# A change to a kernel

A Trainium2 kernel in raw Bass. Each change is traced through the code before it is run; then its result is given, and at the end why.

## The inputs

From the reference program:

~~~python
D_MODEL = 2048
BATCH = 1
SEQ = 256
DEPTH = 1
CHUNK = 64
Q_BLOCK = 128
HEAD_DIM = 128
D_MIX = D_MODEL
D_SB = D_MIX // 2
D_CH = D_MIX - D_SB
N_HEADS_SB = D_SB // HEAD_DIM
N_HEADS_CH = D_CH // HEAD_DIM
LEFT_CHUNKS = 8
BAND = LEFT_CHUNKS + 1
REL_CLIP = 256
N_REL = REL_CLIP + CHUNK
D_IN = 4 * D_SB + 4 * D_CH
NORM_EPS = 1e-6
NEG_BIG = -1e30
MLA_NOPE = 128
MLA_ROPE = 64
MLA_V = 128
MLA_HEADS = D_MODEL // MLA_V
MLA_Q_RANK = 768
MLA_KV_RANK = 512
MLA_QK = MLA_NOPE + MLA_ROPE
ROPE_THETA = 10000.0
SWA_HEAD_DIM = 64
SWA_HEADS = D_MODEL // SWA_HEAD_DIM
SWA_KV_HEADS = 4
SWA_GROUP = SWA_HEADS // SWA_KV_HEADS
WINDOW = 128
BLOCK = 128
REL_BUCKETS = 32
REL_MAX_DIST = 128
D_FF = 5632
CONV_WIDTH = 3
EPS = 1e-6
NEG = -1e30
MLA_IN = MLA_Q_RANK + MLA_KV_RANK + MLA_ROPE
SWA_Q = SWA_HEADS * SWA_HEAD_DIM
SWA_KV = SWA_KV_HEADS * SWA_HEAD_DIM
N_BRANCH = 2
IN_COLS = MLA_IN + SWA_Q + 2 * SWA_KV + N_BRANCH * D_MODEL
_drawn_inputs = setup_inputs
def setup_inputs(seed=0):
    out = dict(first_inputs(seed))
    for name, value in second_inputs(seed + 1).items():
        if name != "x":
            out[name + "_2"] = value
    return out
def setup_inputs(seed=0):
    import zlib
    import numpy as np
    out = dict(_drawn_inputs(seed))
    spreads = {}
    factors = {'norm_g': 6.122,
     'q_norm_g': 8.0,
     'k_norm_g': 8.0,
     'rel_bias': 8.0,
     'g_q_lat_2': 50.392,
     'g_kv_lat_2': 23.096,
     'sinks_2': 56.128,
     'conv_b_2': 200.0,
     'c_2': 3.509,
     'w_ada_2': 3.298,
     'b_ada_2': 8.0,
     'g_pre_mix_2': 8.0,
     'g_post_mix_2': 8.0,
     'w_in_2': 4.818,
     'w_uq_2': 5.144,
     'w_ukv_2': 4.839,
     'rel_bias_2': 44.38,
     'w_o_2': 4.82,
     'g_pre_ffn_2': 8.0,
     'g_post_ffn_2': 8.0,
     'w_up_2': 4.689,
     'conv_w_2': 4.679,
     'w_down_2': 4.686}
    for name, (base, spread) in spreads.items():
        noise = np.random.default_rng([zlib.crc32(name.encode()), seed]).standard_normal(out[name].shape)
        drawn = base * np.exp(spread * noise) if base else spread * noise
        out[name] = __import__('jax').numpy.asarray(drawn.astype(out[name].dtype))
    for name, factor in factors.items():
        out[name] = (out[name] * factor).astype(out[name].dtype)
    return out
~~~

## The kernel

This version passes the check below. Parts that the changes do not touch are left out, as marked.

~~~python
from contextlib import ExitStack, contextmanager
import numpy as np
import concourse.bass as bass
from concourse import mybir
F32 = mybir.dt.float32
F32R = mybir.dt.float32r
BF16 = mybir.dt.bfloat16
ALU = mybir.AluOpType
ACT = mybir.ActivationFunctionType
AX = mybir.AxisListType
ds = bass.ds
P = 128
SEQ = 256
ST = SEQ // P
D = 2048
KT = D // P
PANEL = 512
SLOTS = KT // 2
AHEAD = 3
RING = 4
EPS = 1e-6
NEG = -1e30
HD = 128
N_A = N_B = 8
CHUNK = 64
REL_CLIP = 256
N_REL = REL_CLIP + CHUNK
# ... lines 28 to 30 left out
SWA_H, SWA_G, SWA_D, WINDOW, BUCKETS = 32, 4, 64, 128, 32
BAND = 2 * WINDOW
FF = 5632
FT = FF // P
TOEP = 384
# ... lines 36 to 39 left out
SH1, SC1, GT1, SH2, SC2, GT2 = range(6)
class Tally:
    def __init__(self, eng, credits):
        self.eng, self.credits = eng, credits
# ... lines 44 to 47 left out
        if self.i is not None and key in self.stride:
# ... lines 49 to 52 left out
    def ready(self, sem, k=1):
        return self._next(("ready", sem.name), k) + self.credits.get(sem.name, 0)
    def free(self, sem, k=1):
        return self._next(("free", sem.name), k)
    def skip(self, sem, k=1, what="ready"):
        self._next((what, sem.name), k)
    @contextmanager
    def loop(self, n, **strides):
        keys = {}
        for name, k in strides.items():
            what, sem = name.split("_", 1)
            keys[(what, sem)] = k
        before = dict(self.count)
        with self.eng.Fori(0, n) as i:
            self.i, self.stride = i, keys
            yield i
            self.i = None
        for key in {*self.count, *keys}:
            moved = self.count.get(key, 0) - before.get(key, 0)
            if moved != keys.get(key, 0):
                raise ValueError(f"{key}: moved {moved}, stride {keys.get(key, 0)}")
            self.count[key] = before.get(key, 0) + n * moved
def block_kernel(nc, x, norm_g, w_in, q_norm_g, k_norm_g, rel_bias, w_out, c_2, w_ada_2, b_ada_2,
# ... lines 76 to 79 left out
    with ctx:
        def sb(name, shape, dt=F32):
            return ctx.enter_context(nc.sbuf_tensor(name, shape, dt))
        semaphores = {}
        credits = {"chunk_used": RING, "acc_free0": 1, "acc_free1": 1,
# ... lines 85 to 97 left out
        aT_hi, aT_lo = aT[:, :, 0, :], aT[:, :, 1, :]
# ... lines 99 to 104 left out
        X = rows(0, D)
        QKV_B = rows(0, 3 * N_B * HD)
        QKV_A = rows(6144, 3 * N_A * HD)
        ADA_1 = arena[:, 12288:12288 + 2 * D]
        ADA_SC2 = arena[:, 16384:16384 + D]
# ... lines 110 to 115 left out
        QS = rows(14336, SWA_H * SWA_D)
# ... lines 117 to 119 left out
        MIX = rows(4096, D)
        G_MIX = arena[:, 8192:8192 + D]
# ... lines 122 to 125 left out
        B_MIX = arena[:, 4096:4096 + D]
        ADA_GT1 = arena[:, 6144:6144 + D]
# ... lines 128 to 157 left out
        GATES = (rows(18432, PANEL), rows(12288, PANEL))
        squares = sb("squares", [P, 4 * ST])
# ... lines 160 to 162 left out
        PS = ctx.enter_context(nc.psum_tensor("PS", [P, 8, 512], F32))
        B_T, B_S0, B_S1, B_P, B_O = 2, 3, 4, 5, 7
        B_G = 6
# ... lines 166 to 176 left out
        win_dram = nc.dram_tensor("window_bias", (SWA_H, TOEP), F32, kind="Internal").ap()
# ... lines 178 to 181 left out
        acc_free = [sem("acc_free0"), sem("acc_free1")]
        gate_ready = sem("gate_ready")
        gates_used = sem("gates_used")
# ... lines 185 to 201 left out
        rows_ready = sem("rows_ready")
        rows_T = sem("rows_T")
        aT_hi_ready, aT_ready = sem("aT_hi_ready"), sem("aT_ready")
# ... lines 205 to 228 left out
        def give(eng, *names):
            for name in names:
                eng.nop().then_inc(semaphores[name], credits[name])
# ... lines 232 to 241 left out
        block = ctx.enter_context(nc.Block())
        PE_PANEL = dict(ready_lo_ready=8, free_acc_free0=1, free_acc_free1=1)
        LANDED = {f"ready_landed{r}": 16 for r in range(RING)}
        ACT_PANEL = dict(**{k: 2 * v for k, v in LANDED.items()}, free_chunk_used=8)
        DVE_PANEL = dict(ready_hi_ready=8)
# ... lines 247 to 252 stand in the diff
            return None if odd or who is None else (*who, j % 4)
        FINAL_ORDER = ((0, 0), (0, 1), (0, 2), (0, 3), (1, 0), (1, 2), (1, 1), (1, 3))
        BY_PE = ((1, 2), (1, 3))
        N_PANELS = 16 + 4 + 3 + 1 + 4 + 4 + 4 + 4
        UQ, N_UQ, N_UKV = 4 * (HD + ROPE), 4 * QT, 4 * VT
        @block.sync
        def _(sp):
            T = Tally(sp, credits)
            n_raw, n_ada, n_bias = [0], [0], [0]
            def load(src, first=False):
# ... lines 263 to 270 left out
                else:
                    dst = dst[:, 0:src.shape[1]]
                sp.dma_start(dst, src).then_inc(landed[m % RING], 16)
            def load_chunk(w, j, c0, first=False, width=PANEL):
                load(w[2 * P * j:2 * P * (j + 1), ds(c0, width)].rearrange("(k p) n -> p k n", p=P), first)
            def load_ada(row, c0):
                j = n_ada[0] % 2
# ... lines 278 to 301 stand in the diff
                sp.dma_start(X[:, :, a:b], x[0, :, a:b].rearrange("(s p) n -> p s n", p=P)).then_inc(x_landed[j], 16)
                if j < RING:
                    load_chunk(W_IN, j, C_B0, first=True)
            def g1_ada(kt0):
                def beside(i, slot):
                    if slot % 2 == 0:
                        load_ada(i * P + kt0 * P, (SH1, SC1)[slot // 4] * D + 1024 * (slot // 2 % 2))
                return beside
            def chunk_bias(h):
                b = n_bias[0] % 2
                n_bias[0] += 1
                sp.wait_ge(bias_used, T.free(bias_used))
                for q0 in (0, CHUNK):
                    first, end = 2 * P * b + CHUNK - q0, 2 * P * (b + 1)
                    src = bass.AP(rel_bias.tensor, h * N_REL, [[1, CHUNK], [1, end - first]])
                    sp.dma_start(bias[q0:q0 + CHUNK, first:end], src).then_inc(bias_landed[b], 16)
            def ada_and_bias(i, slot):
                if slot < 2:
                    chunk_bias(i * 2 + slot)
                g1_ada(6)(i, slot)
            def first_ada(slot):
                if slot in (0, 1, 3, 4):
                    load_ada(0, 1024 * (slot - slot // 3))
            panel(W_IN, C_B0, upto(W_IN, C_B0 + PANEL), first_ada)
            panels(5, W_IN, C_B0 + PANEL, upto(W_IN, 0), g1_ada(1), free_ada_done=4)
# ... lines 327 to 339 stand in the diff
            panel(W_IN2, PANEL, lambda j: load_chunk(W_IN2, j, 2 * PANEL, width=LAT - 2 * PANEL), lambda slot: sc2(1, slot))
            panel(W_IN2, 2 * PANEL, upto(W_IN2, C_KVS), lambda slot: sc2(2, slot), LAT - 2 * PANEL)
            def load_uq(j):
                load(w_uq_2[0, P * (j % QT):P * (j % QT + 1), UQ * (j // QT):UQ * (j // QT + 1)])
# ... lines 344 to 358 left out
            def load_up(j, c0):
                src = w_up_2[0, 4 * P * (j // 2):4 * P * (j // 2 + 1), ds(c0 + (j % 2) * FF, 2 * P)]
# ... lines 361 to 387 left out
            for k, (s, b) in enumerate(FINAL_ORDER):
                cols = slice(PANEL * b, PANEL * (b + 1))
# ... lines 390 to 393 left out
                sp.dma_start(out[0, s * P:(s + 1) * P, cols], X[:, s, cols]).then_inc(stored, 16)
            sp.wait_ge(stored, 16 * 4 * ST)
        @block.gpsimd
        def _(pool):
# ... lines 398 to 416 left out
            nc.gpsimd.memset(ADA_1, 0.0).then_inc(acc_zeroed, 1)
            for t, r, src, n in [(0, C_PREMIX, g_pre_mix_2, KT),
# ... lines 419 to 422 left out
                nc.gpsimd.dma_start(PARAM[r:r + n, t, :], src.rearrange("a (r n) -> (a r) n", n=P)).then_inc(par_landed, 16)
# ... lines 424 to 428 left out
            nc.gpsimd.memset(ADA_SC2, 0.0).then_inc(acc_zeroed, 1)
            pool.wait_ge(win_ready, 1)
            nc.gpsimd.dma_start(win_dram[:, 0:383], expanded).then_inc(win_stored, 16)
            def stage_sb(h):
                pool.wait_ge(sb_transposed, T.free(sb_transposed))
                nc.gpsimd.tensor_copy(stage[:, :, 0, :], QKV_A[:, :, ds(h * HD, HD)])
                nc.gpsimd.tensor_copy(stage[:, :, 1, :], QKV_A[:, :, ds(h * HD + N_A * HD, HD)])\
                    .then_inc(sb_staged, 1)
            pool.wait_ge(acc_free[1], credits["acc_free1"] + 9)
            pool.wait_ge(qk_transposed, credits["qk_transposed"] + N_B)
# ... lines 439 to 445 stand in the diff
            nc.gpsimd.memset(bias[:, 0:384], 0.0).then_inc(pool_step, 1)
            pool.wait_ge(pool_step, 15)
            select(bias[:, 0:P], ALU.is_ge, 0, 1, -1, NEG).then_inc(mask_ready, 1)
            select(bias[:, 2 * P:3 * P], ALU.is_ge, 0, 1, -1, NEG).then_inc(mask_ready, 1)
            def rope(dst, src, heads, done):
# ... lines 451 to 457 left out
                nc.gpsimd.tensor_tensor(dst[:, :, 0:w], src, cosT[:, :, 0:w], ALU.mult).then_inc(pool_step, 1)
# ... lines 459 to 467 left out
            pool.wait_ge(rows_ready, 4)
            for s in range(ST):
                nc.gpsimd.dma_start(x1_dram[s * P:(s + 1) * P, :], X[:, s, :]).then_inc(x_saved, 16)
            pool.wait_ge(rope_landed, 64)
            pool.wait_ge(acc_free[1], credits["acc_free1"] + 16 + 4 + 3)
# ... lines 473 to 482 left out
            def stage_mla(pair):
                pool.wait_ge(qk_transposed, T.free(qk_transposed))
# ... lines 485 to 490 left out
            pool.wait_ge(o_ready, credits["o_ready"] + N_B + MLA_H // 2)
            nc.gpsimd.memset(ADA_GT1, 0.0).then_inc(acc_zeroed, 1)
            def stage_swa(group, j):
                pool.wait_ge(qk_transposed, T.free(qk_transposed))
# ... lines 495 to 500 left out
            pool.wait_ge(acc_free[1], credits["acc_free1"] + 16 + 4 + 4 + 1)
            def window_bias(pair):
                b = pair % 2
                pool.wait_ge(bias_used, T.free(bias_used))
                src = bass.AP(win_dram.tensor, 2 * pair * TOEP, [[1, P], [TOEP, 2], [1, BAND]])
# ... lines 506 to 510 left out
            pool.wait_ge(s_read, credits["s_read"] + N_B + MLA_H)
# ... lines 512 to 533 left out
        def _(act):
            T = Tally(act, credits)
            n = [0]
            def split(width=PANEL):
                m = n[0]
                n[0] += 1
                act.wait_ge(landed[m % RING], T.ready(landed[m % RING], 16))
                act.wait_ge(chunk_used, T.free(chunk_used))
                nc.scalar.activation(part_of(w_hi, m, width), part_of(raw, m, width), ACT.Copy).then_inc(hi_ready, 1)
# ... lines 543 to 546 left out
            def square(src, total):
                width = src.shape[-1]
                dst = s_sb[:, :, :].rearrange("p a b -> p (a b)")[:, 0:width] if width <= Q_RANK else \
                    PS[:, B_S1:B_S1 + 2, :].rearrange("p b n -> p (b n)")[:, 0:width]
                nc.scalar.activation(dst, src, ACT.Square, accum_out=total).then_inc(act_step, 1)
                act.wait_ge(act_step, T.ready(act_step))
# ... lines 553 to 558 left out
            def columns_hi(j, dst, gain=None, shift=None, banks=B_T):
                act.wait_ge(rows_T, T.ready(rows_T))
                bank = PS[:, banks + j % 4, :]
                if gain is None:
                    last = nc.scalar.activation(dst[:, 2 * j:2 * j + 2, :], bank.rearrange("p (k t) -> p k t", k=2),
                                                ACT.Copy)
                else:
                    for k in range(2):
                        last = nc.scalar.activation(dst[:, 2 * j + k, :], bank[:, SEQ * k:SEQ * (k + 1)],
                                                    ACT.Identity, bias=shift(2 * j + k), scale=gain(2 * j + k))
                last.then_inc(aT_hi_ready, 1)
            def first_panel(*columns, out=None, **banks):
                for slot in range(SLOTS):
                    for j in COLUMNS[slot]:
                        columns_hi(j, *columns, **banks)
                    if out is not None and slot == SLOTS - 1:
                        out()
                    split()
# ... lines 577 to 645 left out
            def inv_x(s):
# ... lines 647 to 653 left out
            def gate(func, gates=GATES[1], row_scale=None):
                nc.scalar.activation(spare[:], zero_c[:], func).then_inc(act_step, 1)
                act.wait_ge(act_step, T.ready(act_step))
                act.wait_ge(gates_used, T.free(gates_used))
                for s in range(ST):
                    products(s)
                    nc.scalar.activation(gates[:, s, :], PS[:, s, :], func,
                                         scale=row_scale(s) if row_scale else 1.0).then_inc(acc_free[s], 1)
            SP_ = ACT_PANEL
# ... lines 663 to 708 left out
            GATED = dict(**SP_, ready_acc_ready=1, ready_chunk_used=8)
# ... lines 710 to 737 left out
            def panel(start=None, before=None, func=None, gates=GATES[1], ahead=0, more=0):
                for slot in range(SLOTS):
                    if slot >= ahead:
                        split()
                    if slot == SLOTS - 1 and func is not None:
                        gate(func, gates, inv_x if func == ACT.Silu else None)
                        for _ in range(more):
                            split()
# ... lines 746 to 762 stand in the diff
                    split()
                x1_squares(i + 1)
            act.nop().then_inc(var_ready, 1)
            T.skip(acc_ready, 4)
            T.skip(chunk_used, 4 * SLOTS)
# ... lines 768 to 775 left out
            for slot in range(SLOTS):
                if slot == SLOTS - 1:
                    for s in range(ST):
                        products(s)
                        nc.scalar.activation(KR[:, s, :], PS[:, s, LAT - 2 * PANEL - ROPE:LAT - 2 * PANEL], ACT.Copy)
                        nc.scalar.activation(LATR[:, s, 2 * PANEL:LAT], PS[:, s, 0:LAT - 2 * PANEL], ACT.Copy)\
                            .then_inc(acc_free[s], 1)
# ... lines 783 to 795 left out
            for g in range(4):
                for k in range(QT):
# ... lines 798 to 806 left out
                    if g == 0 and k < 4:
                        part, s = divmod(k, ST)
                        act.wait_ge(acc_free[s], 1 + 16 + 4 + 3)
# ... lines 810 to 830 left out
            panel(("mla", 0))
            with T.loop(3, **SP_, **PAIRS) as i:
                panel(("mla", i + 1), ("mla", i))
            T.skip(acc_ready, 4)
            T.skip(chunk_used, 4 * SLOTS)
            panel(("swa", 0), ("mla", 3), ACT.Sigmoid)
# ... lines 837 to 853 stand in the diff
                mix_squares(p)
                split()
            def x2_square(j):
                s, half = j // 2, j % 2
                act.wait_ge(x2_ready, j + 1)
                square(X[:, s, 1024 * half:1024 * (half + 1)], squares[:, 2 * s + half:2 * s + half + 1])
# ... lines 860 to 882 left out
            def taps(pair, b, summed=None):
                act.wait_ge(conv_sum, summed or T.ready(conv_sum))
                act.wait_ge(y_done, T.free(y_done))
# ... lines 886 to 890 left out
            def silu(b):
                act.wait_ge(conv_d, T.ready(conv_d))
                nc.scalar.activation(conv_g[b], conv_g[b], ACT.Silu).then_inc(conv_s, 1)
# ... lines 894 to 957 left out
        def _(dve):
            T = Tally(dve, credits)
            n = [0]
            def split(width=PANEL):
                m = n[0]
                n[0] += 1
                dve.wait_ge(hi_ready, T.ready(hi_ready))
                nc.vector.tensor_tensor(part_of(w_lo, m, width), part_of(raw, m, width),
                                        part_of(w_hi, m, width).bitcast(F32), ALU.subtract).then_inc(lo_ready, 1)
# ... lines 967 to 976 left out
            def gated(s, squares=False):
# ... lines 978 to 1016 left out
            def mod_sums(part, bank):
                dve.wait_ge(ada_cols, T.ready(ada_cols))
                total = tmp_b[:, 0, :]
                link(nc.vector.tensor_reduce(total, PS[:, bank:bank + 4, :].rearrange("p b (k n) -> p (b k) n", k=4),
                                             AX.X, ALU.add))
                nc.vector.tensor_tensor(mod[:, part, :], total, col[:, C_ADA + KT * part:C_ADA + KT * (part + 1)],
                                        ALU.add).then_inc(mod_ready, 1)
                T.skip(mod_ready)
# ... lines 1025 to 1043 left out
            def row_mean(s, parts):
# ... lines 1045 to 1047 left out
                nc.vector.tensor_scalar(v, v, 1.0 / D, EPS, ALU.mult, ALU.add).then_inc(std_ready, 1)
# ... lines 1049 to 1051 left out
            def diagonals(at, n=ST):
# ... lines 1053 to 1055 left out
                last.then_inc(rows_ready, 2)
            def columns_lo(j, dst, hi, gain=None, shift=None, banks=B_T):
                dve.wait_ge(aT_hi_ready, T.ready(aT_hi_ready))
                bank = PS[:, banks + j % 4, :]
                if gain is not None and shift is None:
# ... lines 1061 to 1064 left out
                    last.then_inc(aT_ready, 1)
                    T.skip(aT_ready)
                    return
                if gain is not None:
                    dve.wait_ge(aT_ready, T.ready(aT_ready, 0))
                    for k in range(2):
                        last = nc.vector.tensor_scalar(full[:, SEQ * k:SEQ * (k + 1)], bank[:, SEQ * k:SEQ * (k + 1)],
                                                       gain(2 * j + k), shift(2 * j + k), ALU.mult, ALU.add)
                    link(last)
                    bank = full
# ... lines 1075 to 1080 stand in the diff
                               [list(whole.ap[0])] + ([[BAND, heads]] if heads > 1 else []) + [[-1, n]])
            def first_panel(beside, *columns, out=None, **banks):
                for slot in range(SLOTS):
                    for j in COLUMNS[slot]:
                        columns_lo(j, *columns, **banks)
                    if out is not None and slot == SLOTS - 1:
                        out()
                    split()
                    beside(slot)
            def softmax(kind, scale, i=None, j=None):
                b = None if j is None else j % 2
                dve.wait_ge(scores_done, T.ready(scores_done))
                dve.wait_ge(p_transposed, T.free(p_transposed))
# ... lines 1094 to 1119 left out
                if kind == "swa":
                    nc.vector.scalar_tensor_tensor(
                        out=smx[:, 4:8].rearrange("p (t e) -> p t e", t=ST), in0=top, scalar=-1.0,
                        in1=minus_sink[:, :, ds(i * 8 + 2 * j, 2)], op0=ALU.mult, op1=ALU.min).then_inc(nm_full, 1)
# ... lines 1124 to 1143 left out
            def stage_b(h):
                dve.wait_ge(qk_transposed, T.free(qk_transposed))
                src = QKV_B[:, :, 0:2 * N_B * HD].rearrange("p s (k n) -> p s k n", k=2)[:, :, :, ds(h * HD, HD)]
                r = inv_b[:, :, :].rearrange("p s (k h) -> p s k h", k=2)[:, :, :, ds(h, 1)].to_broadcast([P, ST, 2, HD])
                nc.vector.tensor_tensor(stage[:], src, r, ALU.mult).then_inc(stage_full, 1)
# ... lines 1149 to 1172 left out
            def ada_piece(acc, p, slot, kt0):
                if slot % 2 == 0:
                    ada(acc, slot // 2 % 2, p * 2 + (kt0 + slot // 4))
# ... lines 1176 to 1259 left out
            for p, (start, before) in enumerate(((("sb", 0), None), (("sb", 1), ("sb", 0)), (None, ("sb", 1)),
                                                 (None, None))):
                for slot in range(SLOTS):
                    split()
                    heads(slot, start, before)
# ... lines 1265 to 1289 stand in the diff
                        add_out((i + 2) * PANEL)
                    split()
                    ada_piece(ADA_SC2, i + 2, slot, 0)
            gain(0, C_PREMIX, SC1)
            mean(0, [D], 4)
# ... lines 1295 to 1353 left out
            def panel(p, start, before, out, acc=None):
                for slot in range(SLOTS):
                    split()
                    if acc is not None:
                        ada_piece(acc, p, slot, 0)
                    elif slot == SLOTS - 1:
                        out(p)
                    heads(slot, start, before)
                if acc is not None:
                    out(p)
# ... lines 1364 to 1370 left out
            def gate_mla(p):
# ... lines 1372 to 1375 left out
                last.then_inc(gates_used, 1)
# ... lines 1377 to 1380 left out
            with T.loop(3, **OUTP, **HEADS4, ready_win_landed0=32, ready_win_landed1=32, ready_bias_used=4,
                        ready_acc_free0=1, ready_acc_free1=1, ready_dve_step=8) as i:
                panel(i + 1, ("swa", i + 1), ("swa", i), gate_mla, ADA_GT1)
            dve.wait_ge(acc_zeroed, 4)
            def gate_swa(p):
                for s in range(ST):
                    gated(s)
                    o = QS[:, s, ds(p * PANEL, PANEL)]
                    link(nc.vector.tensor_tensor(o, o, GATES[1][:, s, :], ALU.mult))
# ... lines 1390 to 1404 stand in the diff
                ada_piece(ADA_SH2[1], 0, slot, 8)
                if slot in (3, 6):
                    half = slot // 6
# ... lines 1408 to 1414 stand in the diff
            def o_out(i, rows=range(ST)):
# ... lines 1416 to 1425 stand in the diff
                    ada_piece(ADA_SH2[1], p, slot, 8)
                o_out(p)
                split()
            for slot in range(SLOTS - 2):
# ... lines 1430 to 1432 left out
            def residual(s):
                inverse_rms(s, 1)
                dve.wait_ge(acc_free[s], 1 + N_PANELS)
                for half in range(2):
                    cols = slice(1024 * half, 1024 * (half + 1))
                    nc.vector.scalar_tensor_tensor(out=X[:, s, cols], in0=MIX[:, s, cols], scalar=stat[:, 8 + s:9 + s],
                                                   in1=X[:, s, cols], op0=ALU.mult, op1=ALU.add).then_inc(x2_ready, 1)
# ... lines 1440 to 1470 left out
            def y_split(kt, slot):
                dve.wait_ge(y_hi, T.ready(y_hi))
                nc.vector.tensor_tensor(aT_lo[:, slot, :], YT[:, ds(kt, 1), :].rearrange("p a t -> p (a t)"),
                                        aT_hi[:, slot, :].bitcast(F32), ALU.subtract).then_inc(y_ready, 1)
# ... lines 1475 to 1491 left out
            first_panel(lambda slot: None, aT_lo, aT_hi, lambda k: gains[:, 1, k:k + 1], lambda k: mod[:, SH2, k:k + 1],
                        banks=B_UP1)
# ... lines 1494 to 1544 left out
            def final(s, b):
                cols = slice(PANEL * b, PANEL * (b + 1))
# ... lines 1547 to 1568 left out
        def _(pe):
# ... lines 1570 to 1578 left out
            def chunk(slot, kts, a_hi=None, a_lo=None, width=PANEL, k0=0, bank=0, wait=True):
                a_hi, a_lo = a_hi or aT_hi, a_lo or aT_lo
                m = n[0] % RING
                n[0] += 1
                pe.wait_ge(lo_ready, T.ready(lo_ready))
                wh = w_hi[:, m, :].rearrange("p (k n) -> p k n", k=2)
                wl = w_lo[:, m, :].rearrange("p (k n) -> p k n", k=2)
                for s in range(ST):
                    if slot == 0 and wait:
                        pe.wait_ge(acc_free[s], T.free(acc_free[s]))
                    for k in range(2):
                        kt = 2 * slot + k
                        mm = three(PS[:, bank + s, 0:width], a_hi[:, k0 + kt, s * P:(s + 1) * P], a_lo[:, k0 + kt, s * P:(s + 1) * P],
                                   wh[:, k, 0:width], wl[:, k, 0:width], kt == 0, kt == kts - 1)
                    if slot == kts // 2 - 1 and s == 0:
                        mm.then_inc(acc_ready, 1)
                mm.then_inc(chunk_used, 1)
            def row_by_row(slots, bank):
                at = [(n[0] + j) % RING for j in range(len(slots))]
                n[0] += len(slots)
                for s in range(ST):
                    for slot, m in zip(slots, at):
                        wh = w_hi[:, m, :].rearrange("p (k n) -> p k n", k=2)
                        wl = w_lo[:, m, :].rearrange("p (k n) -> p k n", k=2)
                        if s == 0:
                            pe.wait_ge(lo_ready, T.ready(lo_ready))
                        for k in range(2):
                            kt = 2 * slot + k
                            mm = three(PS[:, bank + s, :], aT_hi[:, kt, s * P:(s + 1) * P], aT_lo[:, kt, s * P:(s + 1) * P],
                                       wh[:, k, :], wl[:, k, :], False, kt == KT - 1)
                        if s == 1:
                            mm.then_inc(chunk_used, 1)
                        elif slot == SLOTS - 1:
                            mm.then_inc(acc_ready, 1)
            def keep_busy(n, bank):
                for _ in range(n):
                    pe.transpose(PS[:, bank, 0:P], ident[:], ident[:])
            def transpose_group(j, src, scale=None, banks=B_T):
                for k in range(2):
                    for s in range(ST):
                        dst = PS[:, banks + j % 4, SEQ * k + P * s:SEQ * k + P * (s + 1)]
                        if scale is None:
                            tr = pe.transpose(dst, src(s, 2 * j + k), ident[:])
                        else:
                            tr = pe.matmul(dst, src(s, 2 * j + k), diag[:, scale(2 * j + k) + s, :], start=True,
                                           stop=True)
                tr.then_inc(rows_T, 1)
            def first_panel(src, scale=None, banks=B_T, step=None):
                def plain(slot, columns):
                    columns(slot + 1)
                    chunk(slot, KT)
                step = step or plain
                pe.wait_ge(rows_ready, T.ready(rows_ready, 2))
                base = T.ready(aT_ready, 8) - 8
                for j in range(4):
                    transpose_group(j, src, scale, banks)
                for slot in range(SLOTS):
# ... lines 1636 to 1641 stand in the diff
                                   stop=True)
                mm.then_inc(spread_done, 1)
            def ada_transpose(acc, bank):
                for k in range(KT):
                    tr = pe.transpose(PS[:, bank + k // 4, P * (k % 4):P * (k % 4 + 1)], acc[:, P * k:P * (k + 1)],
                                      ident[:])
                tr.then_inc(ada_cols, 1)
# ... lines 1649 to 1652 left out
            def head_T(kind, j=0):
                pe.wait_ge(stage_full, T.ready(stage_full))
                pe.wait_ge(qkT_full, T.free(qkT_full))
# ... lines 1656 to 1664 left out
            def mla_S(i, j):
                if j % 2 == 0:
                    pe.wait_ge(qkT_full, T.ready(qkT_full))
                pe.wait_ge(s_read, T.free(s_read))
# ... lines 1669 to 1675 left out
            def head_S(kind):
                pe.wait_ge(qkT_full, T.ready(qkT_full))
                pe.wait_ge(s_read, T.free(s_read))
# ... lines 1679 to 1685 left out
            def head_P(kind):
                pe.wait_ge(p_done, T.ready(p_done))
                pe.wait_ge(pT_full, T.free(pT_full))
# ... lines 1689 to 1692 left out
            def head_O(kind, v, heads=1, w=HD):
                pe.wait_ge(pT_full, T.ready(pT_full))
                pe.wait_ge(o_done, T.free(o_done))
# ... lines 1696 to 1701 left out
            def sb_T():
                pe.wait_ge(sb_staged, T.ready(sb_staged))
                pe.wait_ge(sb_qkT, T.free(sb_qkT))
# ... lines 1705 to 1739 left out
            base = T.ready(aT_ready, 8) - 8
# ... lines 1741 to 1744 left out
            for slot in range(SLOTS):
                pe.wait_ge(aT_ready, base + slot + 1)
# ... lines 1747 to 1775 left out
            pe.wait_ge(o_done, credits["o_done"] + N_B)
# ... lines 1777 to 1780 left out
            def panel(start=None, before=None, columns_read=None):
                for slot in range(SLOTS):
# ... lines 1783 to 1795 left out
                        else:
                            sb_Z(h[2] % 2) if h[0] == "sb" else head_S(h[0])
                    if h := due(slot, 0, start, before):
                        if h[0] == "sb":
# ... lines 1800 to 1817 stand in the diff
            keep_busy(36, B_G)
            first_panel(lambda s, k: X[:, s, P * k:P * (k + 1)], lambda k: 0)
            for slot in range(SLOTS):
                chunk(slot, KT)
            for slot in range(SLOTS):
                chunk(slot, KT, width=LAT - 2 * PANEL)
            base = T.ready(aT_ready, 5) - 5
            for slot in range(SLOTS):
                chunk(slot, KT)
                if slot < 5:
                    if slot == 4:
                        pe.wait_ge(aT_ready, base + 1)
                    transpose_group(slot, lambda s, k: LATR[:, s, P * k:P * (k + 1)])
            pe.wait_ge(aT_ready, base + 5)
# ... lines 1832 to 1850 left out
            for g in range(4):
                for kt in range(QT):
# ... lines 1853 to 1856 left out
                    for a in range(2):
                        if first:
                            pe.wait_ge(q_out, 3 * g + a - 2) if g else pe.wait_ge(acc_free[a], T.free(acc_free[a], 0) + 1)
# ... lines 1860 to 1867 left out
                    if (g, kt) == (0, 1):
                        pe.wait_ge(kr_ready, 1)
                        pe.wait_ge(ada_done, credits["ada_done"] + 64 + 32)
# ... lines 1871 to 1899 left out
            pe.wait_ge(ada_done, credits["ada_done"] + 64 + 32 + 16)
# ... lines 1901 to 1903 left out
            panel(("mla", 0), columns_read=6)
            for i in range(3):
                panel(("mla", i + 1), ("mla", i))
            panel(("swa", 0), ("mla", 3))
# ... lines 1908 to 1932 stand in the diff
                m = n[0] % RING
                n[0] += 1
                pe.wait_ge(lo_ready, T.ready(lo_ready))
                wh = w_hi[:, m, :].rearrange("p (k n) -> p k n", k=4)
                wl = w_lo[:, m, :].rearrange("p (k n) -> p k n", k=4)
                bank = (B_UP1 if odd else 0) + 2 * (slot % 2)
# ... lines 1939 to 1945 left out
                if slot == 0:
                    T.free(conv_sum)
                    pe.wait_ge(conv_sum, T.free(conv_sum))
# ... lines 1949 to 1957 left out
            pe.wait_ge(acc_free[0], 1 + N_PANELS)
            pe.wait_ge(acc_free[1], 1 + N_PANELS)
# ... lines 1960 to 1965 left out
            for slot in range(SLOTS):
                up_chunk(slot, True)
                if slot == 4:
                    pe.wait_ge(ada_done, credits["ada_done"] + 64 + 96 + 32)
                    pe.wait_ge(conv_sum, credits["conv_sum"] + FT - 2)
                    spread(ADA_GT2, 0, range(4))
            def down(j, at, s, half, first, last, used=False):
                for c in range(2):
                    cols = slice(PANEL * c, PANEL * (c + 1))
# ... lines 1975 to 1985 left out
            for s in range(ST):
                if s == 1:
                    pe.wait_ge(conv_sum, credits["conv_sum"] + FT + 2)
# ... lines 1989 to 2056 left out
~~~

## The check

Each version is built for the chip and then run in the instruction-level simulator with its race detector on. The run must end, and the outputs must be finite and agree with the reference within bounds. A version can fail by a data race, a semaphore race, a deadlock, NaN or inf, wrong values, a read of memory that it has not written, or a refusal by the build. The simulator fills memory that was never written with NaN and refuses most reads of bytes that still belong to an earlier tile. The race detector takes semaphore waits and drains, with what follows from them, as order. Queue order serves between TensorE's matmuls and transposes, except in the row-tile case below; on another engine it does not order a compute instruction's write after an earlier compute instruction's read, whatever the distance. It also counts as data races, when nothing orders them, two engines on one PSUM bank and 32-partition quadrant, reads included; two matmuls from different row tiles of one tiling mode into one bank and quadrant; and two Pool instructions in which different Q7 cores both read or both write the same 16 partitions, the cores being counted from each operand's start partition. A wait on an engine's compute instruction covers its earlier compute instructions. Most reads of SBUF or PSUM bytes last written under another tensor's name are refused, padding included.

## Change 1, to the kernel above

~~~diff
--- before.py
+++ after.py
@@ -247,6 +247,10 @@
         START_B = (1, 3)
         X_PIECES = ((0, 256), (256, 512), (512, 1024), (1024, 1536), (1536, D))
         COLUMNS = ((0, 1), (2, 3), (4,), (5,), (6,), (7,), (), ())
+        EARLY = 6
+        LATE_COLUMNS = ((), (), (), (6,), (7,), (), (), ())
+        B_ROT = 4
+        B_SPREAD = 4
         def due(slot, after, start, before):
             j, odd = divmod(slot - after, 2)
             who = start if j >= 0 else before
@@ -278,24 +282,26 @@
                 n_ada[0] += 1
                 sp.wait_ge(ada_done, T.free(ada_done))
                 sp.dma_start(ada_raw[:, j, :], w_ada_2[0, ds(row, P), ds(c0, 1024)]).then_inc(ada_landed[j], 16)
-            def panel(w, c0, following, beside=None, width=PANEL):
+            def panel(w, c0, following, beside=None, width=PANEL, block=lambda j: j):
                 for slot in range(SLOTS):
                     if slot + RING < SLOTS:
-                        load_chunk(w, slot + RING, c0, width=width)
+                        load_chunk(w, block(slot + RING), c0, width=width)
                     else:
                         following(slot + RING - SLOTS)
                     if beside is not None:
                         beside(slot)
-            def panels(n, w, c0, following, beside=None, **strides):
+            def panels(n, w, c0, following, beside=None, block=lambda j: j, **strides):
                 strides = dict(ready_lo_ready=8, **strides)
                 if n > 1:
                     with T.loop(n - 1, **strides) as i:
-                        panel(w, i * PANEL + c0, lambda j: load_chunk(w, j, i * PANEL + (c0 + PANEL)),
-                              None if beside is None else lambda slot: beside(i, slot))
+                        panel(w, i * PANEL + c0, lambda j: load_chunk(w, block(j), i * PANEL + (c0 + PANEL)),
+                              None if beside is None else lambda slot: beside(i, slot), block=block)
                 last = c0 + PANEL * (n - 1)
-                panel(w, last, following, None if beside is None else lambda slot: beside(n - 1, slot))
-            def upto(w, c0):
-                return lambda j: load_chunk(w, j, c0)
+                panel(w, last, following, None if beside is None else lambda slot: beside(n - 1, slot), block=block)
+            def upto(w, c0, block=lambda j: j):
+                return lambda j: load_chunk(w, block(j), c0)
+            def turned(j):
+                return (j + SLOTS // 2) % SLOTS
             W_IN, W_OUT, W_IN2, W_O = w_in[0], w_out[0], w_in_2[0], w_o_2[0]
             C_B0 = 4 * N_A * HD
             for j, (a, b) in enumerate(X_PIECES):
@@ -327,13 +333,13 @@
             panels(4, W_IN, 0, upto(W_IN, 2048), ada_and_bias, free_ada_done=4, free_bias_used=2)
             panels(2, W_IN, 2048, upto(W_IN, 7168), g1_ada(10), free_ada_done=4)
             panels(2, W_IN, 7168, upto(W_IN, 3072), g1_ada(12), free_ada_done=4)
-            panels(2, W_IN, 3072, upto(W_OUT, 0), g1_ada(14), free_ada_done=4)
+            panels(2, W_IN, 3072, upto(W_OUT, 0, turned), g1_ada(14), free_ada_done=4)
             def ada_piece(part, kt0):
                 def beside(i, slot):
                     if slot % 2 == 0:
                         load_ada(i * (2 * P) + (kt0 + slot // 4) * P, part * D + 1024 * (slot // 2 % 2))
                 return beside
-            panels(4, W_OUT, 0, upto(W_IN2, 0), ada_piece(SC2, 0), free_ada_done=4)
+            panels(4, W_OUT, 0, upto(W_IN2, 0), ada_piece(SC2, 0), block=turned, free_ada_done=4)
             C_KVS = LAT + SWA_H * SWA_D
             sc2 = ada_piece(SC2, 8)
             panel(W_IN2, 0, upto(W_IN2, PANEL), lambda slot: sc2(0, slot))
@@ -439,7 +445,7 @@
             with T.loop(2, free_sb_transposed=4) as i:
                 for j in range(4):
                     stage_sb(i * 4 + j)
-            pool.wait_ge(rows_T, 8 + 8)
+            pool.wait_ge(rows_T, 8 + SLOTS // 2)
             for s in range(ST):
                 nc.gpsimd.dma_start(X[:, s, :], x[0, s * P:(s + 1) * P, :]).then_inc(x_again, 16)
             pool.wait_ge(s_read, credits["s_read"] + N_B)
@@ -746,17 +752,33 @@
                         if func == ACT.Silu:
                             nc.scalar.preload_act_table_set("natural_log_exp_and_others")
                     heads(slot, start, before)
-            for p, (start, before) in enumerate(((("sb", 0), None), (("sb", 1), ("sb", 0)), (None, ("sb", 1)),
-                                                 (None, None))):
-                panel(start, before, ACT.Silu, GATES[0], ahead=int(p > 0), more=int(p < 3))
+            def turning_panel(func, gates, ahead=0):
+                for slot in range(SLOTS):
+                    if slot >= ahead:
+                        split()
+                    if slot >= SLOTS - EARLY:
+                        columns_hi(slot - (SLOTS - EARLY), aT_hi, banks=B_ROT)
+                    if slot == SLOTS - 1:
+                        gate(func, gates, inv_x if func == ACT.Silu else None)
+                        if func == ACT.Silu:
+                            nc.scalar.preload_act_table_set("natural_log_exp_and_others")
+            def turned_panel(out):
+                for slot in range(SLOTS):
+                    if slot == SLOTS - 1 and out is not None:
+                        out()
+                    split()
+                    for j in LATE_COLUMNS[slot]:
+                        columns_hi(j, aT_hi, banks=B_ROT)
+            for p, (start, before) in enumerate(((("sb", 0), None), (("sb", 1), ("sb", 0)), (None, ("sb", 1)))):
+                panel(start, before, ACT.Silu, GATES[0], ahead=int(p > 0), more=1)
+            turning_panel(ACT.Silu, GATES[0], ahead=1)
             for s in range(ST):
                 T.skip(acc_free[s], 12)
             def x1_squares(p):
                 for s in range(ST):
                     act.wait_ge(acc_free[s], T.ready(acc_free[s]))
                     square(X[:, s, ds(p * PANEL, PANEL)], squares[:, ds(p + 4 * s, 1)])
-            first_panel(aT_hi)
-            nc.scalar.preload_act_table_set("natural_log_exp_and_others")
+            turned_panel(None)
             x1_squares(0)
             with T.loop(3, **SP_, ready_act_step=2, ready_acc_free0=1, ready_acc_free1=1) as i:
                 for slot in range(SLOTS):
@@ -837,17 +859,18 @@
             with T.loop(3, **GATED, **HEADS4, ready_act_step=1, free_gates_used=1) as i:
                 panel(("swa", i + 1), ("swa", i), ACT.Sigmoid)
             panel(None, ("swa", 3), ACT.Sigmoid)
-            with T.loop(3, **GATED, ready_act_step=1, free_gates_used=1) as i:
+            with T.loop(2, **GATED, ready_act_step=1, free_gates_used=1) as i:
                 panel(func=ACT.Sigmoid)
+            turning_panel(ACT.Sigmoid, GATES[1])
             def mix_squares(p, rows=range(ST)):
                 for s in rows:
                     products(s)
-                    square(PS[:, 2 * (p % 2) + s, :], squares[:, p + 4 * s:p + 4 * s + 1])
+                    square(PS[:, 2 * ((p + 1) % 2) + s, :], squares[:, p + 4 * s:p + 4 * s + 1])
                     act.nop().then_inc(gate_ready, 1)
             def first_squares():
                 nc.scalar.preload_act_table_set("natural_log_exp_and_others")
                 mix_squares(0)
-            first_panel(aT_hi, out=first_squares)
+            turned_panel(first_squares)
             for p in range(1, 3):
                 for slot in range(SLOTS - 1):
                     split()
@@ -1075,6 +1098,17 @@
                 nc.vector.tensor_tensor(dst[:, 2 * j:2 * j + 2, :], bank.rearrange("p (k t) -> p k t", k=2),
                                         hi[:, 2 * j:2 * j + 2, :].bitcast(F32), ALU.subtract).then_inc(aT_ready, 1)
                 T.skip(aT_ready)
+            def turning(slot):
+                if slot >= SLOTS - EARLY:
+                    columns_lo(slot - (SLOTS - EARLY), aT_lo, aT_hi, banks=B_ROT)
+            def turned_panel(beside, out):
+                for slot in range(SLOTS):
+                    if slot == SLOTS - 1:
+                        out()
+                    split()
+                    for j in LATE_COLUMNS[slot]:
+                        columns_lo(j, aT_lo, aT_hi, banks=B_ROT)
+                    beside(slot)
             def descending(at, n, heads=1):
                 whole = bias[:, :]
                 return bass.AP(whole.tensor, whole.offset + at + n - 1,
@@ -1265,25 +1299,27 @@
                     if p and slot == 0:
                         gate_out(p - 1)
                     g1(slot, p + 12)
+                    if p == 3:
+                        turning(slot)
             gate_out(3)
             dve.wait_ge(gates_used, credits["gates_used"] + 4)
             nc.vector.nop().then_inc(rows_ready, 2)
             OUTP = dict(**DP, **ADA)
             dve.wait_ge(acc_zeroed, 2)
-            def add_out(c0):
+            def add_out(c0, bank=0):
                 dve.wait_ge(x_again, 32)
                 for s in range(ST):
                     products(s)
-                    nc.vector.tensor_tensor(X[:, s, ds(c0, PANEL)], X[:, s, ds(c0, PANEL)], PS[:, s, :],
+                    nc.vector.tensor_tensor(X[:, s, ds(c0, PANEL)], X[:, s, ds(c0, PANEL)], PS[:, bank + s, :],
                                             ALU.add).then_inc(acc_free[s], 1)
-            first_panel(lambda slot: ada_piece(ADA_SC2, 0, slot, 0), aT_lo, aT_hi, out=lambda: add_out(0))
-            mod_sums(SH1, B_T)
+            turned_panel(lambda slot: ada_piece(ADA_SC2, 0, slot, 0), lambda: add_out(0, 2))
+            mod_sums(SH1, B_ROT)
             for slot in range(SLOTS):
                 if slot == SLOTS - 1:
                     add_out(PANEL)
                 split()
                 ada_piece(ADA_SC2, 1, slot, 0)
-            mod_sums(SC1, B_T)
+            mod_sums(SC1, B_ROT)
             with T.loop(2, **OUTP) as i:
                 for slot in range(SLOTS):
                     if slot == SLOTS - 1:
@@ -1390,15 +1426,18 @@
                     o = o.rearrange("p (h n) -> p h n", h=4)
                     last = nc.vector.tensor_tensor(o, o, QO(s, p), ALU.add)
                 last.then_inc(gates_used, 1)
-            def gates_panel(p, before=None):
+            def gates_panel(p, before=None, last=False):
                 for slot in range(SLOTS):
                     split()
                     ada_piece(ADA_GT1, p, slot, 8)
                     heads(slot, None, before)
+                    if last:
+                        turning(slot)
                 gate_swa(p)
             gates_panel(0, ("swa", 3))
-            with T.loop(3, **OUTP, ready_acc_free0=1, ready_acc_free1=1, ready_dve_step=2) as i:
+            with T.loop(2, **OUTP, ready_acc_free0=1, ready_acc_free1=1, ready_dve_step=2) as i:
                 gates_panel(i + 1)
+            gates_panel(3, last=True)
             dve.wait_ge(gates_used, credits["gates_used"] + 4 + 4 + 4)
             nc.vector.nop().then_inc(rows_ready, 2)
             def o_slot(slot):
@@ -1408,7 +1447,7 @@
                     cols = slice(1024 * half, 1024 * (half + 1))
                     dve.wait_ge(spread_done, half + 1)
                     dve.wait_ge(row_landed, 32)
-                    nc.vector.tensor_tensor(B_MIX[:, cols], PS[:, B_G:B_G + 2, :].rearrange("p b n -> p (b n)"),
+                    nc.vector.tensor_tensor(B_MIX[:, cols], PS[:, B_SPREAD:B_SPREAD + 2, :].rearrange("p b n -> p (b n)"),
                                             B_MIX[:, cols], ALU.add).then_inc(g_read, 1)
                     dve.wait_ge(g_read, half + 1)
                     link(nc.vector.tensor_tensor(G_MIX[:, cols], B_MIX[:, cols], G_MIX[:, cols], ALU.mult))
@@ -1416,10 +1455,10 @@
                 cols = slice(PANEL * i, PANEL * (i + 1))
                 for s in rows:
                     gated(s, squares=True)
-                    nc.vector.tensor_tensor(MIX[:, s, cols], PS[:, 2 * (i % 2) + s, :], G_MIX[:, cols],
+                    nc.vector.tensor_tensor(MIX[:, s, cols], PS[:, 2 * ((i + 1) % 2) + s, :], G_MIX[:, cols],
                                             ALU.mult).then_inc(acc_free[s], 1)
             dve.wait_ge(acc_zeroed, 5)
-            first_panel(o_slot, aT_lo, aT_hi, out=lambda: o_out(0))
+            turned_panel(o_slot, lambda: o_out(0))
             for p in range(1, 3):
                 for slot in range(SLOTS - 1):
                     split()
@@ -1636,6 +1675,25 @@
                     step(slot, lambda n: pe.wait_ge(aT_ready, base + n))
                     if slot < 4:
                         transpose_group(slot + 4, src, scale, banks)
+            def turning_panel(src, gated):
+                base = T.ready(aT_ready, 0)
+                for slot in range(SLOTS):
+                    chunk(slot, KT)
+                    if slot == 1:
+                        pe.wait_ge(gates_used, gated)
+                    if 4 < slot <= EARLY:
+                        pe.wait_ge(aT_ready, base + slot - 4)
+                    if slot in range(1, EARLY + 1):
+                        transpose_group(slot - 1, src, banks=B_ROT)
+            def turned_panel(src, step):
+                base = T.ready(aT_ready, 8) - 8
+                for slot in range(SLOTS):
+                    pe.wait_ge(aT_ready, base + slot + 1)
+                    step(slot, lambda n: pe.wait_ge(aT_ready, base + n))
+                    if slot in (2, 3):
+                        if slot == 2:
+                            pe.wait_ge(rows_ready, T.ready(rows_ready, 2))
+                        transpose_group(slot + 4, src, banks=B_ROT)
             def spread(acc, bank, parts):
                 for b, part in enumerate(parts):
                     mm = pe.matmul(PS[:, bank + b, :], ones[:], acc[:, PANEL * part:PANEL * (part + 1)], start=True,
@@ -1800,18 +1858,20 @@
                             sb_T()
                         elif h[0] == "swa" or h[2] % 2 == 0:
                             head_T(h[0], h[2])
-            for start, before in ((("sb", 0), None), (("sb", 1), ("sb", 0)), (None, ("sb", 1)), (None, None)):
+            for start, before in ((("sb", 0), None), (("sb", 1), ("sb", 0)), (None, ("sb", 1))):
                 panel(start, before)
-            keep_busy(14, B_G)
-            pe.wait_ge(acc_free[0], 1 + 16)
-            pe.wait_ge(acc_free[1], 1 + 16)
-            first_panel(lambda s, k: (QKV_A if k < 8 else QKV_B)[:, s, P * (k % 8):P * (k % 8 + 1)])
+            def gated_heads(s, k):
+                return (QKV_B if k < 8 else QKV_A)[:, s, P * (k % 8):P * (k % 8 + 1)]
+            turning_panel(gated_heads, credits["gates_used"] + 3)
+            turned_panel(gated_heads, lambda slot, columns: chunk(slot, KT, bank=2, wait=False))
+            for s in range(ST):
+                T.skip(acc_free[s], 1, "free")
             pe.wait_ge(ada_done, credits["ada_done"] + 64)
-            ada_transpose(ADA_1[:, 0:D], B_T)
+            ada_transpose(ADA_1[:, 0:D], B_ROT)
             for slot in range(SLOTS):
                 chunk(slot, KT)
             pe.wait_ge(mod_ready, 1)
-            ada_transpose(ADA_1[:, D:2 * D], B_T)
+            ada_transpose(ADA_1[:, D:2 * D], B_ROT)
             with T.loop(2, **PE_PANEL) as i:
                 for slot in range(SLOTS):
                     chunk(slot, KT)
@@ -1908,25 +1968,28 @@
             with T.loop(3, **PE_PANEL, **HEADS4) as i:
                 panel(("swa", i + 1), ("swa", i))
             panel(None, ("swa", 3))
-            with T.loop(3, **PE_PANEL) as i:
+            with T.loop(2, **PE_PANEL) as i:
                 panel()
-            keep_busy(20, B_G)
+            def gated_rows(s, k):
+                return QS[:, s, P * k:P * (k + 1)]
+            turning_panel(gated_rows, credits["gates_used"] + 4 + 4 + 3)
             def o_step(slot, columns):
-                columns(slot + 1)
-                chunk(slot, KT)
+                chunk(slot, KT, bank=2, wait=False)
+                if slot == 2:
+                    columns(EARLY)
                 if slot in (2, 5):
                     if slot == 2:
                         pe.wait_ge(ada_done, credits["ada_done"] + 64 + 32 + 16 + 32)
                     else:
                         pe.wait_ge(g_read, 1)
-                    spread(ADA_GT1, B_G, (0, 1) if slot == 2 else (2, 3))
-            first_panel(lambda s, k: QS[:, s, P * k:P * (k + 1)], step=o_step)
+                    spread(ADA_GT1, B_SPREAD, (0, 1) if slot == 2 else (2, 3))
+            turned_panel(gated_rows, o_step)
             for p in range(1, 3):
                 for slot in range(SLOTS):
-                    chunk(slot, KT, bank=2 * (p % 2), wait=p > 1)
+                    chunk(slot, KT, bank=2 * ((p + 1) % 2))
             for slot in range(SLOTS - 3):
-                chunk(slot, KT, bank=2)
-            row_by_row(range(SLOTS - 3, SLOTS), 2)
+                chunk(slot, KT)
+            row_by_row(range(SLOTS - 3, SLOTS), 0)
             pe.wait_ge(ada_done, credits["ada_done"] + 64 + 96)
             ada_reduce(ADA_SH2[1])
             def up_chunk(slot, odd, columns=None):
~~~

### Trace

1. The diff, in order.
 - Constants: EARLY=6, LATE_COLUMNS, B_ROT=4 (banks 4-7), B_SPREAD=4 (banks 4, 5).
 - Sync: `block=` reorders the K blocks of W_OUT through `turned`.
 - Pool: the wait before X is reloaded drops from rows_T 16 to 12.
 - ACT: `turning_panel` and `turned_panel` replace the last gate panel and first_panel, twice. The mix_squares banks swap.
 - DVE: matching `turning` and `turned_panel`, `add_out(bank)`, mod_sums on B_ROT, spread read from bank 4, o_out banks swapped.
 - PE: matching panels. keep_busy and two acc_free waits go, ada_transpose moves to B_ROT, output panel 0 goes to banks 2, 3, and the later banks swap.

2. Do weight rows still meet their activations? `turned(j)=(j+4)%8`. The preload `upto(W_OUT,0,turned)` with j=0..3 fetches blocks 4..7, and panel slots 0..3 fetch `block(4..7)` = 0..3. `gated_heads` gives QKV_B for k<8 and QKV_A after. The old code had A as k<8, so W_OUT rows 1024-2047 belong to B, which is block 4 onward. They match in the loop, the last panel and the hand-over; the next `upto(W_IN2, 0)` is unturned.

3. Is each gated column finished before its early transpose? The gate weights arrive as 7168 (two panels, the B gate) and then 3072 (two panels, the A gate). Groups 0-3 are B and need gates 0, 1. Groups 4, 5 are QKV_A columns 0-511 and need gate 2. Groups 6, 7 need gate 3. PE waits `credits["gates_used"] + 3` at slot 1. DVE runs `gate_out(2)` at slot 0 of p=3, so the wait can be met. Groups 6, 7 come after `rows_ready`, raised behind gate_out(3). In the second use groups 0-5 are QS columns 0-1535, which are gate_swa 0..2, and the wait is 4+4+3.

4. Is aT overwritten while the gate panel still reads it? chunk(j) reads kt 2j and 2j+1. `transpose_group(slot - 1)` follows chunk(slot), so group 0 comes after chunk 1 and group 5 after chunk 6. ACT writes aT_hi[2j:2j+2] only after rows_T counts that transpose. The Trainium skill's TensorE page says matmuls complete in program order, so chunk j has finished reading. DVE writes aT_lo after aT_hi_ready. Groups 6, 7 are transposed in the following panel, so their old columns are past use.

5. Bank reuse in 4-7. Groups 0-3 take 4, 5, 6, 7. Group 4 (slot 5) waits aT_ready base+1 and group 5 (slot 6) base+2, which are DVE's reads of groups 0 and 1, themselves behind ACT's reads. In turned_panel, slot 2 has waited base+3 before group 6 enters bank 6, and slot 3 base+4 before group 7 enters bank 7. `T.ready(aT_ready, 0)` leaves the tally alone, so both panels share one base. Earlier head reads of banks 4-7 end in p=2, or in gates_panel(0); DVE reaches the awaited gates_used increment after them.

6. Can the spread collide? o_step waits `columns(EARLY)`, base+6, before spread writes banks 4, 5, so groups 4 and 5 have been read. The second spread waits g_read 1. DVE reads PS[:, 4:6] after spread_done. ACT's later x2_square writes banks 4, 5 after x2_ready, which DVE raises after those reads. mod_sums uses banks 4-7 after base+8; the second ada_transpose waits mod_ready 1. Closed.

7. Output panel 0 in banks 2, 3 with `wait=False`. Their last users are head transposes and scores, which the gates_used wait of step 3 puts behind. On the first use `T.skip(acc_free[s], 1, "free")` makes panel 1 in banks 0, 1 wait until add_out(0,2) has incremented, which also covers gate 3's read. On the second use there is no skip: call n the count after the last Sigmoid gate. p=1 in bank 0 waits n, p=2 in bank 2 waits n+1 (panel 0 read), p=3 in bank 0 waits n+2 (panel 1 read). Readers: `2*((p+1)%2)` gives 2, 0, 2, 0, and row_by_row uses 0. All agree.

8. Can ACT's and DVE's acc_free increments mix and let a wait pass early? ACT's gate signals the gate values only through acc_free in the lines shown, and DVE must have the gates before gate_out(3) or gate_swa(3). DVE's add_out(0) or o_out(0) follows in its stream, so ACT's increments precede DVE's.

9. Pool's rows_T at 12. The first panel gave 8, so 12 means groups 0-3 have been transposed, which is all of the gated B. X spans arena 0-4095, QKV_B 0-6143, and QKV_A starts at 6144, so groups 4-7 are untouched by the reload. DVE's gate writes to B precede PE's transposes through gates_used. Without the swap to B first this would have been a race; the swap is present.

10. Deadlock? In both old and new code `out()` sits before the slot-7 split, so the splits must already run one chunk ahead; the origin of that lead is left out. With or without the lead, ACT at turning slot 2 splits and then waits for group 0, which needs only chunk 1. Slot 7 waits for group 5, which needs chunk 6 and columns 1. In turned_panel ACT and DVE take group 6 at slot 3 after their splits, while PE issues it after chunk 2. Group 7 follows chunk 3 and is taken at slot 4. PE needs base+7 at slot 6 and base+8 at slot 7. rows_ready comes from DVE before its turned panel. No cycle appears.

11. Counts. ACT takes rows_T 6+2=8; DVE gives aT_ready 6+2=8; PE reserves 8 once. The three Sigmoid iterations become 2 plus one explicit panel on ACT, DVE and PE alike. Silu: `more=1` for p=0..2 and `ahead=1` on the fourth give 9+8+8+7=32 splits, against DVE's 32. MIX overlaps ADA_GT1 and B_MIX, but o_out(0) is at slot 7, after `spread_done` 2 was awaited at slot 6.

12. A left-out place: ada_reduce(ADA_SH2[1]) follows row_by_row, whose output now sits in banks 0, 1 instead of 2, 3. Its bank is not shown, so the point cannot be settled here.

13. Forecast: no printed line gives a fault. The riskiest new access is the write of new columns into aT under the running gate panel; `transpose_group(slot - 1, ...)` after `chunk(slot, KT)`, with ACT's rows_T wait, closes it. The unseen bank of ada_reduce is the residual risk, as a bank conflict. A pass is expected.

Verdict before the run: it passes the check (chance of passing: 80 in 100).

### Result

The version passed the check. It also gave the right result on a Trainium2 chip.

## Why change 1 passed

A near version failed with a data race:

~~~text
PsumBankConflict: PSUM bank conflict (core 0): PE WRITE(PS) and the earlier Activation READ(PS) both use PSUM bank 4, partitions 0-31, and nothing orders them: the earlier instruction is Activation instruction #323 and engine PE is only synchronized with Activation instructions through #322.
Prior Instruction I-2816 : ACT Activation wait:S[rows_T]>=9 out=[dt.float32r@aT_set:[[8192, 128], [512, 2], [1, 256]]] in=[dt.float32@PS_set+2048:[[4096, 128], [1, 512]], 0, 1, 0] func=ActivationFunctionType.Copy  update:S[aT_hi_ready]++1
[cut]
~~~

From that version to this one:

~~~diff
--- before.py
+++ after.py
@@ -1677,8 +1677,11 @@
                         transpose_group(slot + 4, src, scale, banks)
             def turning_panel(src, gated):
+                base = T.ready(aT_ready, 0)
                 for slot in range(SLOTS):
                     chunk(slot, KT)
                     if slot == 1:
                         pe.wait_ge(gates_used, gated)
+                    if 4 < slot <= EARLY:
+                        pe.wait_ge(aT_ready, base + slot - 4)
                     if slot in range(1, EARLY + 1):
                         transpose_group(slot - 1, src, banks=B_ROT)
@@ -1687,5 +1690,5 @@
                 for slot in range(SLOTS):
                     pe.wait_ge(aT_ready, base + slot + 1)
-                    step(slot)
+                    step(slot, lambda n: pe.wait_ge(aT_ready, base + n))
                     if slot in (2, 3):
                         if slot == 2:
@@ -1861,5 +1864,5 @@
                 return (QKV_B if k < 8 else QKV_A)[:, s, P * (k % 8):P * (k % 8 + 1)]
             turning_panel(gated_heads, credits["gates_used"] + 3)
-            turned_panel(gated_heads, lambda slot: chunk(slot, KT, bank=2, wait=False))
+            turned_panel(gated_heads, lambda slot, columns: chunk(slot, KT, bank=2, wait=False))
             for s in range(ST):
                 T.skip(acc_free[s], 1, "free")
@@ -1971,6 +1974,8 @@
                 return QS[:, s, P * k:P * (k + 1)]
             turning_panel(gated_rows, credits["gates_used"] + 4 + 4 + 3)
-            def o_step(slot):
+            def o_step(slot, columns):
                 chunk(slot, KT, bank=2, wait=False)
+                if slot == 2:
+                    columns(EARLY)
                 if slot in (2, 5):
                     if slot == 2:
~~~

The easiest place to break is the reuse of PSUM banks 4 to 7 inside `turning_panel`. Six groups go through four banks, `PS[:, banks + j % 4, ...]` with `B_ROT = 4`, so group 4 returns to bank 4 and group 5 to bank 5. `if 4 < slot <= EARLY: pe.wait_ge(aT_ready, base + slot - 4)` asks for base+1 before group 4 and base+2 before group 5. DVE raises `aT_ready` in `columns_lo`, which first waits `aT_hi_ready`, so both ACT's and DVE's reads of the old group are covered.

The near version lacked that wait. The repair also adds `columns(EARLY)` before the spread of the second use, which this message does not concern. The message names ACT's Copy with `S[rows_T]>=9`, from `PS_set+2048`: 2048 / 512 = bank 4, and 9 = 8 + 1, so group 0 of the first use. The message does not name the PE write; in the printed code the next PE write to bank 4 is group 4's transpose at slot 5. PE knew ACT only through #322, likely the split just ahead of #323, reached through `lo_ready`. Weight splits running ahead do not order the column read that follows them.

The deciding rule comes from the message and the PSUM skill page: two engines on one bank and quadrant must be ordered, reads included.

The trace in hindsight. The forecast was right. Step 5 decided it: it ran the bank rotation and matched base+1 and base+2 to groups 4 and 5, the order the near version lacked. Step 13 ranked the aT overwrite as the riskiest access, whereas the near run broke on bank reuse.

Step 10 could not see where the lead of the splits comes from; its "one chunk ahead" is a minimum. The near message implies at least three if the pair is group 0 against group 4, since a shorter lead would put chunk 5's split after #323.

The pass settles step 12's doubt about the bank of `ada_reduce` in the simulator, and bears out step 10 on deadlock. The chip run gave the right result.

To carry over. When transposes are moved under a running matmul panel and rotate through fewer PSUM banks than there are groups, check that each return to a bank waits for the readers of its previous group. A semaphore from weight splits that run ahead does not cover those reads.
